# A change to a kernel

A Trainium2 kernel in raw Bass. Each change is traced through the code before it is run; then its result is given, and at the end why.

## The inputs

From the reference program:

~~~python
D_MODEL = 1024
BATCH = 1
SEQ = 512
DEPTH = 1
DEC_BATCH = 8
DEC_SEQ = 4
PAST_LEN = 4096
PAGE_SIZE = 128
RET_HEADS = 4
RET_QK_DIM = D_MODEL // 8
RET_V_DIM = D_MODEL // 4
RET_CHUNK = 128
RET_THETA = 10000.0
RET_QK = RET_HEADS * RET_QK_DIM
RET_V = RET_HEADS * RET_V_DIM
ATT_GROUPS = ((128, 1), (512, 4), (2048, 16))
N_GROUPS = 3
ATT_HEADS = 4
ATT_HEAD_DIM = 64
ROPE_DIM = ATT_HEAD_DIM // 4
ROPE_THETA = 500000.0
BAND_BLOCK = 128
ATT_W = N_GROUPS * ATT_HEADS * ATT_HEAD_DIM
ATT_OUT = ATT_HEADS * ATT_HEAD_DIM
D_FF = 2816
CONV_W = 3
EPS = 1e-6
IN_WIDTHS = (RET_QK, RET_QK, RET_V, RET_V, ATT_W, ATT_W, ATT_W, D_MODEL, D_MODEL)
D_IN = 2 * RET_QK + 2 * RET_V + 3 * ATT_W + 2 * D_MODEL
kernel_name = 'hybrid_retention_dilated_attn_convffn_step'
F32 = jnp.float32
_drawn_inputs = setup_inputs
def setup_inputs(seed: int = 0) -> dict:
    key = jax.random.key(seed)
    ks = jax.random.split(key, 24)
    nrm = jax.random.normal
    L = DEPTH
    def gain(k):
        return 1.0 + 0.02 * nrm(k, (L, D_MODEL), F32)
    def win_len(w):
        return min(w, PAST_LEN)
    return {
        'x_prompt': nrm(ks[0], (BATCH, SEQ, D_MODEL), F32),
        'x_sample': nrm(ks[1], (DEC_BATCH, DEC_SEQ, D_MODEL), F32),
        'cache_kv_g0': nrm(ks[2], (L, DEC_BATCH, win_len(ATT_GROUPS[0][0]), 2, ATT_HEADS, ATT_HEAD_DIM), F32),
        'cache_kv_g1': nrm(ks[3], (L, DEC_BATCH, win_len(ATT_GROUPS[1][0]), 2, ATT_HEADS, ATT_HEAD_DIM), F32),
        'cache_kv_g2': nrm(ks[4], (L, DEC_BATCH, win_len(ATT_GROUPS[2][0]), 2, ATT_HEADS, ATT_HEAD_DIM), F32),
        'state_ret': 0.5 * nrm(ks[5], (L, DEC_BATCH, RET_HEADS, RET_QK_DIM, RET_V_DIM), F32),
        'state_conv': nrm(ks[6], (L, DEC_BATCH, CONV_W - 1, 2 * D_FF), F32),
        'norm_mix_pre': gain(ks[7]),
        'w_in': nrm(ks[8], (L, D_MODEL, D_IN), F32) * D_MODEL ** -0.5,
        'w_branch_ret': nrm(ks[9], (L, RET_V, D_MODEL), F32) * RET_V ** -0.5,
        'w_branch_attn': nrm(ks[10], (L, ATT_OUT, D_MODEL), F32) * ATT_OUT ** -0.5,
        'w_out': nrm(ks[11], (L, D_MODEL, D_MODEL), F32) * D_MODEL ** -0.5,
        'norm_mix_post': gain(ks[12]),
        'norm_ffn_pre': gain(ks[13]),
        'w_ffn_up': nrm(ks[14], (L, D_MODEL, 2 * D_FF), F32) * D_MODEL ** -0.5,
        'conv_w': nrm(ks[15], (L, CONV_W, 2 * D_FF), F32) * CONV_W ** -0.5,
        'conv_b': 0.02 * nrm(ks[16], (L, 2 * D_FF), F32),
        'w_ffn_down': nrm(ks[17], (L, D_FF, D_MODEL), F32) * D_FF ** -0.5,
        'norm_ffn_post': gain(ks[18]),
    }
def setup_inputs(seed=0):
    import zlib
    import numpy as np
    out = dict(_drawn_inputs(seed))
    spreads = {}
    factors = {'norm_mix_post': 3.51, 'norm_ffn_pre': 2.754, 'conv_b': 3.427, 'norm_ffn_post': 5.004}
    for name, (base, spread) in spreads.items():
        noise = np.random.default_rng([zlib.crc32(name.encode()), seed]).standard_normal(out[name].shape)
        drawn = base * np.exp(spread * noise) if base else spread * noise
        out[name] = __import__('jax').numpy.asarray(drawn.astype(out[name].dtype))
    for name, factor in factors.items():
        out[name] = (out[name] * factor).astype(out[name].dtype)
    return out
~~~

## The kernel

This version passes the check below. Parts that the changes do not touch are left out, as marked.

~~~python
import itertools
import math
from contextlib import ExitStack
import numpy as np
import concourse.bass as bass
from concourse import mybir
D = 1024
KT = D // 128
SEQ = 512
NB = 8
DT = 4
TS = NB * DT
NTOK = SEQ + TS
# ... lines 14 to 17 left out
GROUPS = ((128, 1), (512, 4), (2048, 16))
NG, AH, HD = 3, 4, 64
# ... lines 20 to 24 left out
S_RET, S_ATT, S_RG, S_GB, S_GA, S_BA = 0, 16, 34, 42, 58, 66
# ... lines 26 to 30 left out
BLOCKS = ([(S_RET + 4 * n, 4, 2, 512) for n in range(4)] + [(S_ATT + 4 * n, 4, 2, 512) for n in range(4)]
# ... lines 32 to 37 left out
ROOTS = {key: n + 1 for n, key in enumerate((("m", 0), ("m", 1), ("h", 0), ("h", 1), ("m", 2), ("h", 2), ("m", 3), ("h", 3), ("m", 4), ("h", 4)))}
HEAD_COLS = {0: slice(0, 128), 1: slice(128, 256), 4: slice(256, 288), 2: slice(288, 416), 3: slice(416, 544)}
UP_HALVES = ((0, 288), (288, 256))
def rows(i):
    return 128 if i < 4 else TS
def cols(i):
    return slice(128 * i, 128 * i + rows(i))
def band_blocks(qb):
    return range(max(qb - 1, 0), qb + 1)
def score_width(qb):
# ... lines 48 to 54 stand in the diff
assert sum(PIECES_RG) + sum(PIECES_GB) == 48
def psum_uses():
    order = []
    for i in range(TILES):
        for half in range(2):
            order.append((("x", i, half), 5 + (2 * i + half) % 3))
    turned = lambda b: [(("t", b, i), 5 + i % 3) for i in range(TILES)]
    order += turned(BLK_RQ) + turned(BLK_RK)
    for c in range(4):
# ... lines 64 to 79 left out
    order += [(("st",), 4), (("sn",), 5), (("o", 7), 4), (("sp",), 6), (("spn",), 4), (("sv",), 7), (("so",), 5)]
    order += [(("ba", n, half), 5 + (2 * n + half) % 3) for n in range(KT) for half in range(2)]
    order.append((("os",), 5))
    for p, i in enumerate(NORM_ORDER):
# ... lines 84 to 87 left out
    for key, bank in order:
        out[key] = (bank, seen.get(bank, 0))
        seen[bank] = seen.get(bank, 0) + 1
# ... lines 91 to 93 left out
SPLIT_NO = {k: n for n, k in enumerate(SPLIT_KEYS)}
CA_FIELDS = (("ident", 128), ("acos", TILES * 16), ("asin", TILES * 16), ("amask", MASK_AT[4]), ("ms0", 128), ("mnew", NG * 32), ("hsel", 4))
CR_FIELDS = (("rcos", TILES * 64), ("rsin", TILES * 128), ("decT", RH * 128), ("qdec", RH * 128), ("kdec", RH),
             ("decTs", RH * 32), ("qdecs", RH * 32), ("kdecs", RH), ("kown", NB))
# ... lines 98 to 105 left out
def constant_tables():
# ... lines 107 to 114 left out
    pos[4, :TS] = PAST + np.arange(TS) % DT
# ... lines 116 to 127 left out
    for qb in range(4):
# ... lines 129 to 131 left out
        at_ = 4 * q + r
        masks += [np.where(j >= at_ if kb < qb else j <= at_, 0.0, NEG) for kb in band_blocks(qb)]
# ... lines 134 to 155 left out
    put(cr, CR_AT, "kown", (np.arange(3 * TS) % TS // 4)[:, None] == np.arange(NB)[None])
# ... lines 157 to 160 left out
GAMMA_STEP = [float(x) for x in np.exp(log_decay() * DT)]
def build_layer(nc, a, o):
    F, R = mybir.dt.float32, mybir.dt.float32r
# ... lines 164 to 166 left out
    def sb(name, at, shape, dt=F):
        return nc.alloc_sbuf_tensor_at(name, shape, dt, offset=base + 4 * at)
    T1h = sb("T1h", 0, [128, KT, NTOK], R)
    T1l = sb("T1l", 4352, [128, KT, NTOK], R)
    T1s = sb("T1s", 8704, [128, KT, TS])
    assert 8704 + KT * TS <= 8960
# ... lines 173 to 179 left out
    STAT = CONVP + 8 * FT
# ... lines 181 to 189 left out
    assert CR_N <= 2304
    X = (STAT + 144 + 7) // 8 * 8
    ATT = X + 17168
    SCR = ATT + 10368
    END = (229368 - base) // 4
    assert SCR + 7936 <= END, (SCR, END)
    cr_t = sb("cr", X, [128, CR_N])
    QT = X + 2304
# ... lines 198 to 200 left out
    V0 = QT + 6912
    vt = sb("v", V0, [128, 4, D])
    vs = sb("v_s", V0 + 4096, [128, D])
    RBq = sb("rope_q", V0 + 5120, [128, TILES, 512])
    assert V0 + 7680 <= ATT
    aqT = sb("aqT", ATT, [128, 6, NTOK])
    akT = sb("akT", ATT + 3264, [128, 6, NTOK])
    av = sb("av", ATT + 6528, [128, 4, 768])
    avs = sb("av_s", ATT + 9600, [128, 768])
    xin = sb("xin", ATT, [128, TILES, D])
    gpre = sb("gpre", ATT + 5120, [128, D])
    xn = sb("xn", ATT + 6144, [128, 2, D])
    junk = sb("junk", ATT + 8192, [128, D])
    rjunk = sb("rjunk", 8960, [128, DV])
    at = SCR
# ... lines 216 to 225 left out
    qm = sb("qm", at, [128, 2, NB, 32]); at += 512
    km = sb("km", at, [128, NB, 128], R); at += 1024
    PTs = sb("PTs", at, [128, RH, 32]); at += 128
    assert at <= END, (at, END)
    rTh = sb("rTh", X, [128, KT, NTOK], R)
    rTl = sb("rTl", X + 4352, [128, KT, NTOK], R)
    assert X + 8704 <= V0
    oT = (sb("oT0", SCR + 5760, [128, 4, NTOK]), sb("oT1", SCR, [128, 4, NTOK]))
    assert SCR + 5760 + 4 * NTOK <= END
    gt = sb("gt", V0 + 5120, [128, 4, NTOK])
    assert V0 + 5120 + 4 * NTOK <= V0 + 7680
    mixr = sb("mixr", V0, [128, KT, NTOK])
    gexp = sb("gexp", V0 + 5120, [128, NTOK])
    at = SCR
    sc = sb("sc", at, [128, 2, 512]); at += 1024
    pT = sb("pT", at, [128, 2, 512]); at += 1024
    qbc = [sb(f"qbc{n}", SCR + 2176 + 512 * n, [128, 2, 256]) for n in range(3)]
    assert 4 * NTOK <= 2176 and 2176 + 1536 <= 3840
    at = SCR + 3840
    kvk = sb("kvk", at, [128, 3, 2, 256]); at += 1536
    sTk = sb("sTk", at, [128, NG, 128]); at += 384
    aoh = sb("aoh", at, [128, 2, NTOK], R); at += 2 * NTOK
    aol = sb("aol", at, [128, 2, NTOK], R); at += 2 * NTOK
# ... lines 249 to 256 stand in the diff
    pad1 = sb("pad1", at, [128, 2, 1024]); at += 2048
    pnew = sb("pnew", at, [128, NG, 128]); at += 384
    qbd = [sb(f"qbd{g}", place, [128, 2, 128]) for g, place in enumerate((8704, 8960, V0 + 7424))]
    assert V0 + 5120 + 4 * NTOK <= V0 + 7424
    osel = sb("osel", at, [128, 4, HD]); at += 256
    orow = sb("orow", at, [128, HD]); at += 64
    aosf = sb("aosf", at, [128, 2, 32]); at += 64
    assert at <= SCR + 3840
    MT = ATT
    mTh = sb("mTh", MT, [128, KT, NTOK], R)
    mTl = sb("mTl", MT + 4352, [128, KT, NTOK], R)
    mTs = sb("mTs", MT + 8704, [128, KT, TS])
    mtmp = sb("mtmp", SCR, [128, 3, NTOK])
    xo = sb("xo", X, [128, TILES, D])
    xr = sb("xr", X + 5120, [128, TILES, D])
    gpost = sb("gpost", X + 10240, [128, D])
    gffn = sb("gffn", X + 11264, [128, D])
    tmpn = sb("tmpn", SCR + 1200, [128, 2, D])
    hn = sb("hn", SCR + 3248, [128, 2, D])
    njunk = sb("njunk", SCR + 5296, [128, D])
    out_split = [sb(f"out_split{n}", 2 * SLOT * n, [128, 2, SLOT], R) for n in range(4)]
    apart_hi = {S_OUT + 4: sb("apart_hi0", ATT + 9216, [128, SLOT], R), S_OUT + 6: sb("apart_hi1", X + 12288, [128, SLOT], R),
                S_OUT + 7: sb("apart_hi2", X + 13312, [128, SLOT], R)}
    apart_lo = {S_OUT + 4: sb("apart_lo0", SCR + 6912, [128, SLOT], R), S_OUT + 6: sb("apart_lo1", X + 14336, [128, SLOT], R),
                S_OUT + 7: sb("apart_lo2", X + 15360, [128, SLOT], R)}
    assert SCR + 6912 + SLOT <= END and ATT + 9216 + SLOT <= SCR
    fTh = sb("fTh", X + 5120, [128, FT * NTOK], R)
    fTl = sb("fTl", X + 17088, [128, FT * NTOK], R)
    fTs = sb("fTs", X + 29056, [128, FT * TS])
    U0 = X + 30464
    UW = 2 + SEQ + NB * 6
# ... lines 288 to 292 left out
    assert U0 + 3376 + 68 * FT <= END
# ... lines 294 to 297 left out
    assert U0 + 2048 <= U0 + 6 * UW
# ... lines 299 to 308 left out
    def sem(name):
        return ctx.enter_context(nc.semaphore(name))
    w_raw = [sem(f"w_raw{n}") for n in range(2)]
    w_hi, w_lo, w_used, w_seen = sem("w_hi"), sem("w_lo"), sem("w_used"), sem("w_seen")
    b_full = sem("b_full")
    b_free = [sem(f"b_free{i}") for i in range(TILES)]
    a_free = [sem(f"a_free{n}") for n in range(2)]
# ... lines 316 to 323 left out
    act_step, dve_step, pool_step = sem("act_step"), sem("dve_step"), sem("pool_step")
# ... lines 325 to 330 left out
    s1_out = [sem(f"s1_out{n}") for n in range(4)]
    on_sq, rt_ready, os_first = sem("on_sq"), sem("rt_ready"), sem("os_first")
    o_ready = sem("o_ready")
    e_ready, r_ready, r_hi, r_lo = sem("e_ready"), sem("r_ready"), sem("r_hi"), sem("r_lo")
    k_out, av_out = sem("k_out"), sem("av_out")
    qs_out = sem("qs_out")
    state_out_done = sem("state_out_done")
    windows_moved = sem("windows_moved")
# ... lines 339 to 345 stand in the diff
    s_max, s_exp, o_row, os_hi, os_lo = (sem(n) for n in ("s_max", "s_exp", "o_row", "os_hi", "os_lo"))
    branch_done = sem("branch_done")
    mix_sum, mix_hi, mix_lo = sem("mix_sum"), sem("mix_hi"), sem("mix_lo")
    n_sq, n_rt, x2_ready, h_ready = sem("n_sq"), sem("n_rt"), sem("x2_ready"), sem("h_ready")
    u_evac = [sem(f"u_evac{n}") for n in range(2)]
    conv_done, tail_done, head_ready, conv_tap = sem("conv_done"), sem("tail_done"), sem("head_ready"), sem("conv_tap")
    gelu_done, f_done, f_hi, f_lo = sem("gelu_done"), sem("f_done"), sem("f_hi"), sem("f_lo")
    half_sq, half_bias, x_scaled = sem("half_sq"), sem("half_bias"), sem("x_scaled")
# ... lines 354 to 373 left out
    w_dram, kv_dram = a["weights"], [a[f"cache_kv_g{g}"] for g in range(NG)]
# ... lines 375 to 379 left out
    def _(sp):
# ... lines 381 to 401 left out
        def move(g, b, piece, pieces):
            n = (GROUPS[g][0] - DT) * 512 // pieces
            inner = {0: 1, 1: 1, 2: 7}[g]
            flat = lambda t: t[0, bass.ds(b, 1)].rearrange("a w c h d -> (a w c h d)")
            cut = lambda t, at_: flat(t)[at_ + n * piece:at_ + n * piece + n].rearrange("(e r c) -> e r c", e=16, r=inner)
            sp.dma_start(cut(o[f"s_kv_g{g}"], 0), cut(kv_dram[g], DT * 512)).then_inc(windows_moved, 16)
        def load_beside_moves(first, b0):
            with sp.Fori(0, NB // 2) as it:
                for e in range(5):
                    load(it * 10 + (first + 2 * e))
# ... lines 412 to 421 left out
        load_beside_moves(S_UP + 2, NB // 2)
        with sp.Fori(0, (NSLOT - S_UP - 42) // 2) as it:
            load(it * 2 + (S_UP + 42))
        sp.wait_ge(k_out, 16 * (NG + 2))
        sp.wait_ge(av_out, 16 * (NG + 1))
        for g in range(NG):
            W = GROUPS[g][0]
            for which in range(2):
                sp.dma_start(o[f"s_kv_g{g}"][0, :, W - DT:W, which].rearrange("b t h d -> b t (h d)"),
                             new_kv_dram[:, which, 256 * g:256 * g + 256].rearrange("(b t) n -> b t n", b=NB)
                             ).then_inc(windows_moved, 16)
        sp.wait_ge(windows_moved, 16 * (NB * (8 + 2 + 1) + 2 * NG))
        for p, i in enumerate(LAST_ORDER):
# ... lines 435 to 441 left out
    def _(pool):
# ... lines 443 to 464 left out
        def store_prompt(which, g, prompt, signal):
            order = "(p n) h d -> p n (h d)" if which and g else "(n p) h d -> p n (h d)"
            dst = o[f"p_kv_g{g}"][0, 0, :, which].rearrange(order, p=128)
            pool.dma_start(dst, prompt[:, 4 - min(GROUPS[g][0], SEQ) // 128:4]).then_inc(signal, 16)
        pool.wait_ge(w_used, 2)
# ... lines 470 to 474 left out
        for c in range(4):
# ... lines 476 to 493 left out
            nc.gpsimd.tensor_tensor(km[0:3 * TS], ks3[0:3 * TS].bitcast(F).unsqueeze(1).broadcast_to([3 * TS, NB, 128]),
                                    crv("kown")[0:3 * TS].unsqueeze(2).broadcast_to([3 * TS, NB, 128]), ALU.mult
                                    ).then_inc(km_ready, 1)
            if c >= 1:
# ... lines 498 to 500 left out
                elif c == 2:
# ... lines 502 to 518 left out
        for g in range(NG):
            store_prompt(1, g, av[:, 0:4, 256 * g:256 * g + 256], av_out)
        pool.dma_start(new_kv_dram[:, 1, :], avs[0:TS, :]).then_inc(av_out, 16)
# ... lines 522 to 524 left out
        def load_piece(n):
            b, g, t = n // 6, n // 2 % NG, 2 * (n % 2)
            if n >= 3:
                pool.wait_ge(s_step, n - 2)
            if g == 0:
                pool.dma_start(kvk[:, n % 3, 0, :], kv_dram[0][0, b, :, 0].rearrange("n h d -> n (h d)")
                               ).then_inc(kk_in[n % 3], 16)
            else:
                src = kv_dram[g][0, b].rearrange("(n r) c h d -> n r c (h d)", r=GROUPS[g][1])[:, t:t + 2, 0]
# ... lines 534 to 537 left out
        pool.wait_ge(k_out, 16 * (NG + 2))
        for n in range(3):
            load_piece(n)
        for g in range(NG):
            last = nc.gpsimd.memset(qbd[g][:], 0.0)
        step(last)
        for g in range(NG):
            for hp in range(2):
                for par in range(2):
                    dst = qbd[g][64 * par:64 * par + 64, hp, :].rearrange("p (n h) -> p n h", h=4)[:, :, 2 * hp + par]
                    last = nc.gpsimd.tensor_copy(dst, aqT[64 * par:64 * par + 64, 2 * g + hp, SEQ:NTOK])
# ... lines 549 to 576 stand in the diff
            r = rows(i)
            pool.dma_start(xr[0:r, i, :], a["x_prompt"][0, 128 * i:128 * i + 128, :] if i < 4 else
                           a["x_sample"].rearrange("b t d -> (b t) d")).then_inc(x_again[i], 16)
        pool.wait_ge(w_raw[1], 16 * ((S_OUT + 5) // 2 + 1))
        load_residual(4)
        pool.dma_start(gpost[:], a["norm_mix_post"].broadcast_to([128, D])).then_inc(g2_in, 16)
        pool.wait_ge(w_raw[0], 16 * ((S_OUT + 6) // 2 + 1))
        load_residual(0)
        pool.dma_start(gffn[:], a["norm_ffn_pre"].broadcast_to([128, D])).then_inc(g2_in, 16)
        for i in (1, 2, 3):
            load_residual(i)
        pool.wait_ge(w_used, S_UP)
# ... lines 589 to 613 left out
        pool.wait_ge(k_out, 16 * (NG + 2))
        pool.wait_ge(av_out, 16 * (NG + 1))
# ... lines 616 to 618 left out
    def _(act):
# ... lines 620 to 624 left out
        def w_split(s):
            act.wait_ge(w_raw[s % 2], 16 * (s // 2 + 1))
            if S_OUT <= s <= S_OUT + 4:
                act.wait_ge(w_used, S_BA)
            elif s in (S_OUT + 5, S_UP):
                act.wait_ge(w_used, S_BA + (1 if s == S_UP else 2))
            elif s in (S_OUT + 6, S_OUT + 7):
                act.wait_ge(mix_sum, KT)
            elif s >= 2:
                act.wait_ge(w_used, s - 1)
# ... lines 635 to 644 left out
        def tile_end(bi, i):
            if i == 3:
                act.wait_ge(w_used, sum(BLOCKS[bi][:2]))
            else:
                act.wait_ge(b_full, 4 * bi + (2, 3, 4, 0, 1)[i])
        def sample_rows(b, width, dst, scales):
            quarter = width // 4
            ends, at_ = [], 0
            for w, scale in scales:
                at_ += w
                ends.append((at_, scale))
# ... lines 656 to 660 left out
        def evac_block(bi, dst, sample_dst, scales):
            tile_end(bi, 4)
            sample_rows(P[4], BLOCKS[bi][3], sample_dst, scales).then_inc(b_free[4], 1)
            for i in range(4):
                tile_end(bi, i)
                at_ = 0
                for w, scale in scales:
                    ins = nc.scalar.activation(dst(i)[:, at_:at_ + w], P[i][:, at_:at_ + w], ACT.Copy, scale=scale)
                    at_ += w
                ins.then_inc(b_free[i], 1)
        def turn_evac(bi):
            for i in range(TILES):
# ... lines 673 to 677 left out
                elif bi == BLK_RK:
                    parts = ((kT, 0, 0, 4),)
                elif bi == BLK_AQ:
                    parts = ((aqT, 0, 0, 4),)
                elif bi == BLK_AQK:
# ... lines 683 to 702 left out
        def roots(bi, x, junk_, at_, squared, rooted):
            act.wait_ge(half_bias, 2)
            for p, i in enumerate(LAST_ORDER):
# ... lines 706 to 712 left out
                nc.scalar.activation(junk_[0:r, 0:512], src, ACT.Square, accum_out=ss_n[0:r, at_ + i:at_ + i + 1]
                                     ).then_inc(squared, 1)
                act.wait_ge(squared, p + 1)
                nc.scalar.activation(rt_n[0:r, at_ + i:at_ + i + 1], ss_n[0:r, at_ + i:at_ + i + 1], ACT.Sqrt, scale=1.0 / D,
# ... lines 717 to 719 left out
        for i in range(TILES + 1):
# ... lines 721 to 729 left out
            if i:
                for half in range(2):
                    split_evac(("x", i - 1, half), T1h, T1s, 4 * half, i - 1)
            if i == 2:
                w_split(1)
        dests = {
# ... lines 736 to 739 left out
            BLK_AQ: (lambda i: RBq[:, i, :], ((512, HD ** -0.5),)),
            BLK_AQK: (lambda i: RBq[:, i, :], ((256, HD ** -0.5), (256, 1.0))),
# ... lines 742 to 780 left out
        for bi in range(BLK_OUT):
            first, n = BLOCKS[bi][:2]
            for s in range(n - 1):
                w_split(first + s + 2)
# ... lines 785 to 809 left out
            w_split(first + n + 1)
# ... lines 811 to 823 left out
        act.wait_ge(k_out, 16 * (NG + 2))
        for s in range(8):
# ... lines 826 to 830 left out
            act.wait_ge(w_used, S_RG + s + 1)
# ... lines 832 to 862 left out
        for s in range(16):
# ... lines 864 to 868 left out
            elif n:
                attended_hi(n - 1)
            w_split(S_GB + s + 2)
            if s % 2 == 0:
                act.wait_ge(w_used, S_GB + s + 1)
                if n:
                    act.wait_ge(a_free[1], 4 + n)
                nc.scalar.activation(gexp[:, 0:HALF], P[0][:, 0:HALF], ACT.Tanh, scale=0.5)
                nc.scalar.activation(gexp[:, HALF:NTOK], P[1][:, 0:HALF], ACT.Tanh, scale=0.5).then_inc(a_free[0], 1)
        def sample_exp():
            act.wait_ge(s_max, 1)
            nc.scalar.activation(srow[:], srow[:], ACT.Exp, bias=nm[:, 0:1], accum_out=den[:, 0:1]).then_inc(s_exp, 1)
        def sample_turned():
# ... lines 882 to 884 left out
            nc.scalar.activation(pad0[:].rearrange("p (q r) -> p q r", q=4)[:, :, 0:16], q4[:, :, 0:16], ACT.Copy)
            nc.scalar.activation(pad0[:].rearrange("p (q r) -> p q r", q=4)[:, :, 48:64], q4[:, :, 16:32], ACT.Copy)
            for g in range(2):
                src = b[:, 128 * (g + 1):128 * (g + 2)].rearrange("p (q j h) -> p q j h", q=4, j=8)
                dst = pad1[:, g, :].rearrange("p (q r) -> p q r", q=4)
# ... lines 890 to 894 left out
        def sample_attended():
            b = filled(act, ("so",))
            src = b[0:HD, 0:128].rearrange("p (n h) -> p n h", h=4)
            for h in range(AH):
                last = nc.scalar.activation(aosf[64 * (h % 2):64 * (h % 2) + 64, h // 2, :], src[:, :, h], ACT.Copy)
            last.then_inc(bank_free[USES[("so",)][0]], 1)
            emptied(act, ("so",))
            nc.scalar.activation(aoh[:, :, SEQ:NTOK], aosf[:], ACT.Copy).then_inc(os_hi, 1)
        for n in range(KT):
            if n == 0:
# ... lines 905 to 917 stand in the diff
            nc.scalar.activation(mTs[:, n, :], mtmp[:, n % 3, SEQ:NTOK], ACT.Copy, scale=0.5).then_inc(mix_hi, 1)
        for n in range(KT):
            if n in (1, 3, 5, 7):
                w_split(S_OUT + n // 2)
            if n:
                mix_high(n - 1)
        mix_high(KT - 1)
        def out_evac(i):
# ... lines 926 to 978 left out
        def hidden_hi(p):
            for half in range(2):
                split_evac(("h2", NORM_ORDER[p], half), T1h, None, 4 * half, NORM_ORDER[p])
# ... lines 982 to 997 left out
        def columns(at, n, j):
            q, t1 = n % 2, 2 * n + j + 1
            act.wait_ge(w_used, at * 2 + (S_UP + t1))
# ... lines 1001 to 1012 left out
        def product_hi(at, n):
# ... lines 1014 to 1016 left out
            place = (lambda x, w: bass.ds(x, w)) if not isinstance(at, int) else (lambda x, w: slice(x, x + w))
            nc.scalar.activation(fTh[:, place(at_f, SEQ)], cb[:, 0, 0:SEQ], ACT.Copy)
            nc.scalar.activation(fTh[:, place(at_f + SEQ, TS)].rearrange("p (b t) -> p b t", t=4), samp, ACT.Copy)
            nc.scalar.activation(fTs[:, place(at_s, TS)].rearrange("p (b t) -> p b t", t=4), samp, ACT.Copy
# ... lines 1021 to 1037 left out
        first, n = BLOCKS[BLK_DN][:2]
        for s in range(2 * n):
# ... lines 1040 to 1046 left out
            if first + s + 2 < NSLOT:
                w_split(first + s + 2)
        roots(BLK_DN + 1, fo, fjunk, 10, y_sq, y_rt)
    @block.tensor
    def _(pe):
        mm = nc.tensor.matmul
# ... lines 1053 to 1057 left out
        def turn(key, srcs, n, m=128):
            b, full = open_bank(key)
            for k, src in enumerate(srcs):
                last = nc.tensor.transpose(b[0:m, k * n:(k + 1) * n], src, ident[0:n, 0:n])
            last.then_inc(full, 1)
        def b_block(bi, Th, Tl, Ts, between=None, ready=None, operand=None, tail=1, ahead=0):
            first, n, per, w = BLOCKS[bi]
            quarter = w // 4
            def part(i, k, slot, kk):
# ... lines 1067 to 1074 left out
                one = mm(P[i][:, 0:w], xh, Wh, start=st, stop=False)
                mm(P[i][:, 0:w], xh, Wl, start=False, stop=False)
                return one, mm(P[i][:, 0:w], xl, Wh, start=False, stop=sp_)
            def sample_part(s):
                slot = first + s
# ... lines 1080 to 1088 left out
                for kk in range(per):
                    k = s * per + kk
                    for j in range(4):
                        at_ = kk * w + quarter * j
                        made.append(mm(P[4][32 * j:32 * j + TS, 0:quarter], Ts(k), wraw[:, slot % 2, at_:at_ + quarter],
# ... lines 1094 to 1096 left out
            for s in range(n):
                slot = first + s
# ... lines 1099 to 1130 left out
                if late:
                    made = [one for both in pair for one in sample_part(both)]
                    made[0].then_inc(w_used, 1)
                    made[-1].then_inc(w_seen, len(pair))
                else:
                    if pair:
                        ones[0].then_inc(w_seen, len(pair) + (ahead if s + 2 >= n else 0))
                    last.then_inc(w_used, tail if s == n - 1 else 1)
# ... lines 1139 to 1141 left out
        def a_tile(slot, Th, Tl, kt, banks, mid=None, w0=0):
            for half in range(2):
                if half and mid:
                    mid()
                dst = P[banks + half][:, 0:HALF]
                c = slice(HALF * half, HALF * half + HALF)
                for k in range(kt):
                    cut = slice(w0 + 128 * k, w0 + 128 * k + 128)
                    Wh, Wl = whi[:, slot % 2, cut], wlo[:, slot % 2, cut]
                    mm(dst, Wh, Th[:, k, c], start=k == 0, stop=False)
                    mm(dst, Wh, Tl[:, k, c], start=False, stop=False)
                    last = mm(dst, Wl, Th[:, k, c], start=False, stop=k == kt - 1)
            return last
        pe.wait_ge(ident_in, 16)
        def turn_wide(key, src, i, par):
            for half in range(2):
                turn((key, i, half), [src[0:rows(i), par, 128 * k:128 * k + 128] for k in range(4 * half, 4 * half + 4)],
# ... lines 1159 to 1162 left out
        T1 = (lambda k, c: T1h[:, k, c], lambda k, c: T1l[:, k, c], lambda k: T1s[:, k, :])
        T1_by_class = (lambda k, c: T1h[:, k, c.start // 128:SEQ:4], lambda k, c: T1l[:, k, c.start // 128:SEQ:4], T1[2])
        def turn_block(bi):
            src = RBk if bi == BLK_RK else RBq
            for i in range(TILES):
                pe.wait_ge(rope_done, 5 * ROPE_BLOCKS.index(bi) + i + 1)
                turn(("t", bi, i), [src[0:rows(i), i, 128 * k:128 * k + 128] for k in range(4)], rows(i))
        def scores(c):
# ... lines 1171 to 1174 left out
            for h in range(RH):
                last = mm(b[:, 128 * h:128 * h + 128], kT[:, h, cols(c)], qT[:, h, cols(c)], start=True, stop=True)
            last.then_inc(full, 1)
            if c == 0:
                b, full = open_bank(("Ss",))
                for h in range(RH):
                    last = mm(b[0:TS, 32 * h:32 * h + 32], kT[:, h, SEQ:NTOK], qT[:, h, SEQ:NTOK], start=True, stop=True)
                last.then_inc(full, 1)
        def outputs(c):
# ... lines 1184 to 1187 left out
            for j in range(2):
                b, full = open_bank(("O", c, j))
                for e in range(2):
                    h = 2 * j + e
                    dst = b[:, DV * e:DV * e + DV]
                    last = mm(dst, PT[:, h, :], vt[:, c, DV * h:DV * h + DV], start=True, stop=c == 0)
                    if c:
                        last = mm(dst, qd[:, h, :], state[:, h, :], start=False, stop=True)
                last.then_inc(full, 1)
        def updates(c, j):
            pe.wait_ge(kd_ready, c + 1)
            b, full = open_bank(("U", c, j))
            for e in range(2):
                h = 2 * j + e
                last = mm(b[:, DV * e:DV * e + DV], kd[:, 128 * h:128 * h + 128], vt[:, c, DV * h:DV * h + DV],
                          start=True, stop=True)
            last.then_inc(full, 1)
        def retention_part(c, s):
# ... lines 1206 to 1209 left out
            elif s == 1:
# ... lines 1211 to 1214 left out
            elif s == 2:
# ... lines 1216 to 1218 left out
        def sample_head(h):
            emptied(pe, ("Ss",))
            ob, ofull = open_bank(("Os", h))
            mm(ob[0:TS, 0:DV], PTs[0:TS, h, :], vs[0:TS, DV * h:DV * h + DV], start=True, stop=False)
            pe.wait_ge(qm_ready, h + 1)
            for e in range(2):
                for p in range(4):
                    if e == 0:
                        pe.wait_ge(s0_in[p], 16 * (h + 1))
                    last = mm(ob[32 * p:32 * p + TS, 0:DV], qm[:, h % 2, 2 * p + e, :], S0[:, p, e, :],
# ... lines 1229 to 1233 left out
        def sample_states(h, pairs):
            for p in pairs:
                b, full = open_bank(("Us", h, p))
                for e in range(2):
                    last = mm(b[:, DV * e:DV * e + DV], km[0:3 * TS, 2 * p + e, :], vs3[0:3 * TS, :], start=True, stop=True)
# ... lines 1239 to 1246 left out
        for bi in range(BLK_OUT):
            def between(s, bi=bi):
# ... lines 1249 to 1252 left out
                elif bi == BLK_AV2 and s == 0:
# ... lines 1254 to 1256 left out
        def turn_outputs(g, i):
# ... lines 1258 to 1260 left out
            turn(("r", g, i), [src[:, 128 * (4 * g + k):128 * (4 * g + k) + 128] for k in range(4)], r)
        for s in range(8):
# ... lines 1263 to 1266 left out
            else:
                pe.wait_ge(a_free[s % 2], s // 2)
            a_tile(S_RG + s, T1h, T1l, KT, 2 * (s % 2), (lambda s=s: turn_outputs(s // 2, 4)) if s in (1, 3) else None
                   ).then_inc(w_used, 1)
# ... lines 1271 to 1274 left out
        def att_scores(n):
# ... lines 1276 to 1278 left out
            for g in (1, 2):
                for r in range(4):
                    for e in range(2):
                        half = slice(64 * e, 64 * e + 64)
                        mm(banks[e][0][32 * r:32 * r + 32, deep * (g - 1):deep * g],
                           aqT[half, 2 * g + hp, 128 * qb + 32 * r:128 * qb + 32 * r + 32], akT[half, 2 * g + hp, r:128 * (qb + 1):4],
                           start=True, stop=True)
            first = band_blocks(qb)[0]
            for e in range(2):
                half = slice(64 * e, 64 * e + 64)
                mm(banks[e][0][:, 2 * deep:score_width(qb)], aqT[half, hp, tile], akT[half, hp, 128 * first:tile.stop],
                   start=True, stop=True).then_inc(banks[e][1], 1)
        def att_turn(n):
            qb = n // 2
            deep = 32 * (qb + 1)
            for e in range(2):
# ... lines 1295 to 1298 left out
                for k in range(len(band_blocks(qb))):
                    at_ = 2 * deep + 128 * k
                    last = nc.tensor.transpose(b[:, 256 + 128 * k:384 + 128 * k], sc[:, e, at_:at_ + 128], ident)
                last.then_inc(full, 1)
        def att_values(n):
# ... lines 1304 to 1308 left out
            for k, kb in enumerate(band_blocks(qb)):
                for e in range(2):
                    h = 64 * (2 * hp + e)
                    mm(b[64 * e:64 * e + 64, 0:128], av[:, kb, h:h + 64], pT[:, e, 256 + 128 * k:384 + 128 * k],
                       start=k == 0, stop=False)
            for g in (1, 2):
                for r in range(4):
                    for e in range(2):
                        h = 256 * g + 64 * (2 * hp + e)
                        at_ = 128 * (g - 1) + 32 * r
                        last = mm(b[64 * e:64 * e + 64, 32 * r:32 * r + 32], av[0:deep, r, h:h + 64],
                                  pT[0:deep, e, at_:at_ + 32], start=False, stop=g == 2 and r == 3)
# ... lines 1321 to 1325 left out
        for s in range(16):
            slot, n = S_GB + s, s // 2
# ... lines 1328 to 1338 left out
            pe.wait_ge(a_free[s % 2], 4 + n)
            if s % 2 == 0:
                a_tile(slot, T1h, T1l, KT, 0, middle).then_inc(w_used, 1)
            else:
                a_tile(slot, rTh, rTl, KT, 2, middle).then_inc(w_used, 1)
        def sample_scores():
            pe.wait_ge(s_step, 48)
            turn(("st",), [sTk[:, g, :] for g in range(NG)], 128)
            pe.wait_ge(qbd_ready, 1)
            b, full = open_bank(("sn",))
            for g in range(NG):
                for hp in range(2):
                    last = mm(b[:, 32 * g:32 * g + 32], qbd[g][:, hp, :], akT[:, 2 * g + hp, SEQ:NTOK], start=hp == 0, stop=hp == 1)
            last.then_inc(full, 1)
        def sample_turn():
            pe.wait_ge(s_probs, 1)
            turn(("sp",), [srow[:, g, 0:128] for g in range(NG)], 128)
            turn(("spn",), [srow[:, g, 128:160] for g in range(NG)], 128, 32)
        def sample_values(e, g):
            if e == 0 and g == 0:
                emptied(pe, ("sp",))
# ... lines 1360 to 1387 stand in the diff
            elif n == 1:
# ... lines 1389 to 1405 stand in the diff
            for half in range(2):
                b, full = open_bank(("ba", n, half))
                dst = b[:, 0:HALF]
                c = slice(HALF * half, HALF * half + HALF)
                for k in range(2):
                    cut = slice(w0 + 128 * k, w0 + 128 * k + 128)
                    Wh, Wl = whi[:, slot % 2, cut], wlo[:, slot % 2, cut]
                    mm(dst, Wh, aoh[:, k, c], start=k == 0, stop=False)
                    mm(dst, Wh, aol[:, k, c], start=False, stop=False)
                    last = mm(dst, Wl, aoh[:, k, c], start=False, stop=k == 1)
                last.then_inc(full, 1)
        def branch_slot_done(n):
            emptied(pe, ("ba", n, 1))
            pe.sem_inc(w_used, 1)
        def out_sample(bi, s, b):
            first, n, per, w = BLOCKS[bi]
            slot, quarter = first + s, w // 4
            pe.wait_ge(w_raw[slot % 2], 16 * (slot // 2 + 1))
            for kk in range(per):
                k = s * per + kk
                for j in range(4):
                    at_ = kk * w + quarter * j
                    last = mm(b[32 * j:32 * j + TS, 0:quarter], mTs[:, k, :], wraw[:, slot % 2, at_:at_ + quarter],
                              start=k == 0, stop=k == n * per - 1)
            return last
        def out_tile(bi, i, s, seen=0, full=False):
            first, n, per, w = BLOCKS[bi]
            hi, lo = w_halves(first + s)
            for kk in range(per):
                k = s * per + kk
                Wh, Wl = hi[:, kk * w:(kk + 1) * w], lo[:, kk * w:(kk + 1) * w]
                one = mm(P[i][:, 0:w], mTh[:, k, cols(i)], Wh, start=k == 0, stop=False)
# ... lines 1438 to 1441 left out
                mm(P[i][:, 0:w], mTh[:, k, cols(i)], Wl, start=False, stop=False)
                last = mm(P[i][:, 0:w], mTl[:, k, cols(i)], Wh, start=False, stop=k == n * per - 1)
# ... lines 1444 to 1450 left out
        def out_step(s):
# ... lines 1452 to 1457 left out
            for i in range(4):
# ... lines 1459 to 1461 left out
                if s == 3:
                    if i < 3:
                        last.then_inc(b_full, 1)
                    else:
                        last.then_inc(w_used, 4)
# ... lines 1467 to 1469 left out
        pe.wait_ge(a_free[0], 16)
        pe.wait_ge(a_free[1], 16)
# ... lines 1472 to 1486 left out
        def out_rows(p, turned):
# ... lines 1488 to 1497 left out
            if i == 3:
                last.then_inc(w_used, 4)
# ... lines 1500 to 1505 left out
        def up_half(j, half):
            at_, width = UP_HALVES[half]
            dst = P[2 * j + half][:, 0:width]
            c = slice(at_, at_ + width)
            for k in range(KT):
                cut = slice(128 * k, 128 * k + 128)
                Wh, Wl = whi[:, j, cut], wlo[:, j, cut]
                mm(dst, Wh, T1h[:, k, c], start=k == 0, stop=False)
                mm(dst, Wh, T1l[:, k, c], start=False, stop=False)
                last = mm(dst, Wl, T1h[:, k, c], start=False, stop=k == KT - 1)
# ... lines 1516 to 1536 left out
        up_half(0, 1).then_inc(w_used, 1)
        up_half(1, 1).then_inc(w_used, 1)
        def up_pair(at, n):
            for j in range(2):
# ... lines 1541 to 1543 left out
                up_half(j, 1).then_inc(w_used, 1)
# ... lines 1545 to 1565 left out
    def _(dve):
# ... lines 1567 to 1621 left out
        for i in range(TILES + 1):
# ... lines 1623 to 1628 left out
            if i:
                for half in range(2):
                    split_evac(("x", i - 1, half), T1h, T1l, 4 * half, i - 1)
# ... lines 1632 to 1660 left out
        def sample_queries(h):
            if h >= 2:
                filled(dve, ("Os", h - 2))
            dst = bass.AP(qm, (h % 2) * 256, [[512, 128], [36, NB], [1, DT]])
            v.tensor_tensor(dst, qT[:, h, SEQ:NTOK].rearrange("p (b t) -> p b t", t=DT),
                            crv("qdecs", RH)[:, h, :].rearrange("p (b t) -> p b t", t=DT), ALU.mult).then_inc(qm_ready, 1)
# ... lines 1667 to 1693 left out
        for bi in range(BLK_OUT):
            first, n = BLOCKS[bi][:2]
            for s in range(n - 1):
                w_split(first + s + 2)
# ... lines 1698 to 1712 left out
            w_split(first + n + 1)
# ... lines 1714 to 1721 left out
        def sample_piece():
            n = next(pieces)
            b, g, t = n // 6, n // 2 % NG, 2 * (n % 2)
            dve.wait_ge(kk_in[n % 3], 16 * (n // 3 + 1))
            dve.wait_ge(q_in[n % 3], 16 * (n // 3 + 1))
            if n:
                dve.wait_ge(s_step, n)
            keys = kvk[:, n % 3, 0, :].unsqueeze(1).broadcast_to([128, 2, 256]) if g == 0 else kvk[:, n % 3]
            step(v.tensor_tensor(prod[:].rearrange("p (t n) -> p t n", t=2), keys, qbc[n % 3][:], ALU.mult))
            v.tensor_reduce(sTk[:, g, 16 * b + 4 * t:16 * b + 4 * t + 8], prod[:].rearrange("p (k d) -> p k d", d=HD), AX.X,
                            ALU.add).then_inc(s_step, 1)
        def gated_output(k):
# ... lines 1734 to 1736 left out
            dve.wait_ge(a_free[k % 2], k // 2 + 1)
# ... lines 1738 to 1741 left out
        for s in range(8):
# ... lines 1743 to 1748 left out
            ins.then_inc(a_free[s % 2], 1)
# ... lines 1750 to 1789 left out
        for s in range(16):
# ... lines 1791 to 1794 left out
            elif n:
                attended_lo(n - 1)
            sample_piece()
            w_split(S_GB + s + 2)
            if s % 2:
                dve.wait_ge(w_used, S_GB + s + 1)
                dve.wait_ge(a_free[0], 4 + n + 1)
                gated(n, gexp[:], 2, mixr[:, n, :], a_free[1])
            for _ in range(PIECES_GB[s] - 1):
                sample_piece()
        def sample_softmax():
            b = filled(dve, ("st",))
            v.tensor_tensor(srow[:, 0, 0:128], b[:, 0:128], cav("ms0"), ALU.add)
            v.tensor_copy(srow[:, 1:3, 0:128], b[:, 128:384].rearrange("p (g n) -> p g n", g=2)).then_inc(bank_free[4], 1)
            b = filled(dve, ("sn",))
            v.tensor_tensor(srow[:, :, 128:160], b[:, 0:96].rearrange("p (g n) -> p g n", g=NG), cav("mnew", NG), ALU.add
                            ).then_inc(bank_free[5], 1)
            emptied(dve, ("sn",))
            step(v.tensor_reduce(rden[:, 0:1], srow[:], AX.XY, ALU.max))
            v.tensor_scalar(nm[:, 0:1], rden[:, 0:1], -1.0, None, ALU.mult).then_inc(s_max, 1)
            dve.wait_ge(s_exp, 1)
            step(v.reciprocal(rden[:, 1:2], den[:, 0:1]))
            v.tensor_scalar(srow[:], srow[:], rden[:, 1:2], None, ALU.mult).then_inc(s_probs, 1)
        def sample_own_head():
            b = filled(dve, ("sv",))
            v.tensor_tensor(osel[:], b[:, 0:256].rearrange("p (h d) -> p h d", h=AH),
                            cav("hsel").unsqueeze(2).broadcast_to([128, AH, HD]), ALU.mult).then_inc(bank_free[7], 1)
            emptied(dve, ("sv",))
            v.tensor_reduce(orow[:], osel[:].rearrange("p h d -> p d h"), AX.X, ALU.add).then_inc(o_row, 1)
        def sample_attended_lo():
            dve.wait_ge(os_hi, 1)
            v.tensor_tensor(aol[:, :, SEQ:NTOK], aosf[:], aoh[:, :, SEQ:NTOK].bitcast(F), ALU.subtract).then_inc(os_lo, 1)
# ... lines 1827 to 1835 stand in the diff
            v.scalar_tensor_tensor(mTl[:, n, :], mtmp[:, p, :], 0.5, mTh[:, n, :].bitcast(F), ALU.mult, ALU.subtract
                                   ).then_inc(mix_lo, 1)
        def branch_gated(n):
            if n >= 3:
                dve.wait_ge(mix_lo, n - 2)
            for half in range(2):
                key = ("ba", n, half)
                b = filled(dve, key)
                c = slice(HALF * half, HALF * half + HALF)
# ... lines 1845 to 1849 left out
        for n in range(KT):
# ... lines 1851 to 1857 left out
        mix_low(KT - 1)
# ... lines 1859 to 1862 left out
        def scaled(out, x, i, at_, gain, signal):
            r = rows(i)
            rs = rs_n[0:r, at_ + i:at_ + i + 1]
            step(v.reciprocal(rs, rt_n[0:r, at_ + i:at_ + i + 1]))
# ... lines 1867 to 1893 left out
        def hidden_lo(p):
            for half in range(2):
                split_evac(("h2", NORM_ORDER[p], half), T1h, T1l, 4 * half, NORM_ORDER[p])
# ... lines 1897 to 1952 left out
        first, n = BLOCKS[BLK_DN][:2]
        for s in range(2 * n):
            if s == 2 * n - 1:
                half_means(2 * TILES)
            if first + s + 2 < NSLOT:
                w_split(first + s + 2)
# ... lines 1959 to 1965 left out
        for p, i in enumerate(LAST_ORDER):
# ... lines 1967 to 1979 left out
_OUTS = (("y_prompt", (1, SEQ, D)), ("y_sample", (NB, DT, D)),
         ("p_kv_g0", (1, 1, 128, 2, AH, HD)), ("p_kv_g1", (1, 1, 512, 2, AH, HD)), ("p_kv_g2", (1, 1, 512, 2, AH, HD)),
         ("p_ret", (1, 1, RH, DK, DV)), ("p_conv", (1, 1, 2, 2 * DFF)),
         ("s_kv_g0", (1, NB, 128, 2, AH, HD)), ("s_kv_g1", (1, NB, 512, 2, AH, HD)), ("s_kv_g2", (1, NB, 2048, 2, AH, HD)),
         ("s_ret", (1, NB, RH, DK, DV)), ("s_conv", (1, NB, 2, 2 * DFF)))
# ... lines 1985 to 2006 left out
def kernel(**inputs):
# ... lines 2008 to 2016 left out
    arrays["conv_state"] = np.ascontiguousarray(
        inp["state_conv"][0].reshape(NB * 2, 2 * FT, 128).transpose(2, 1, 0).reshape(128, -1))
# ... lines 2019 to 2026 left out
~~~

## The check

Each version is built for the chip and then run in the instruction-level simulator with its race detector on. The run must end, and the outputs must be finite and agree with the reference within bounds. A version can fail by a data race, a semaphore race, a deadlock, NaN or inf, wrong values, a read of memory that it has not written, or a refusal by the build. The simulator fills memory that was never written with NaN and refuses most reads of bytes that still belong to an earlier tile. The race detector takes semaphore waits and drains, with what follows from them, as order. Queue order serves between TensorE's matmuls and transposes, except in the row-tile case below; on another engine it does not order a compute instruction's write after an earlier compute instruction's read, whatever the distance. It also counts as data races, when nothing orders them, two engines on one PSUM bank and 32-partition quadrant, reads included; two matmuls from different row tiles of one tiling mode into one bank and quadrant; and two Pool instructions in which different Q7 cores both read or both write the same 16 partitions, the cores being counted from each operand's start partition. A wait on an engine's compute instruction covers its earlier compute instructions. Most reads of SBUF or PSUM bytes last written under another tensor's name are refused, padding included.

## Change 1, to the kernel above

~~~diff
--- before.py
+++ after.py
@@ -48,7 +48,7 @@
     return 64 * (qb + 1) + 128 * len(band_blocks(qb))
 MASK_AT = tuple(sum(score_width(q) for q in range(qb)) for qb in range(5))
 def value_piece(n):
-    e, g, q = n // 12, n % 12 // 4, n % 4
+    e, g, q = n // 8, 1 + n % 8 // 4, n % 4
     return 2 * q + e, g
 PIECES_RG = 8 * (1,)
 PIECES_GB = 8 * (3, 2)
@@ -249,8 +249,9 @@
     assert at <= SCR + 7936
     prod = sb("prod", X + 8704, [128, 512])
     sga = sb("sga", X, [128, KT, NTOK])
-    kvv = (sb("kvv0", X + 4352, [128, 3, DT, 256]), sb("kvv1", V0 + 4352, [128, 3, DT, 256]),
-           sb("kvv2", ATT + 6528, [128, 3, DT, 256]))
+    kvv = [sb(f"kvv{n}", place, [128, 3, DT, 256]) for n, place in enumerate((ATT, X + 4352, V0 + 4352, ATT + 6528))]
+    kvw = [sb(f"kvw{b}", SCR + 3840 + 256 * b if b < 6 else X + 8288 + 256 * (b - 6), [128, 256]) for b in range(NB)]
+    assert SCR + 3840 + 6 * 256 <= SCR + 5376 and X + 7808 + NG * 160 <= X + 8288 and X + 8800 <= V0
     srow = sb("srow", X + 7808, [128, NG, 160])
     at = SCR
     pad0 = sb("pad0", at, [128, 256]); at += 256
@@ -339,7 +340,8 @@
     maxed, exped, probs = sem("maxed"), sem("exped"), sem("probs")
     o_hi = sem("o_hi")
     kk_in = [sem(f"kk_in{n}") for n in range(3)]
-    kv_in = [sem(f"kv_in{n}") for n in range(9)]
+    kv_in = [sem(f"kv_in{n}") for n in range(12)]
+    kw_in = [sem(f"kw_in{e}") for e in range(2)]
     q_in = [sem(f"q_in{n}") for n in range(3)]
     s_step, pads_ready, qbd_ready, v_used, s_probs = (sem("s_step"), sem("pads_ready"), sem("qbd_ready"),
                                                      sem("v_used"), sem("s_probs"))
@@ -549,28 +551,36 @@
         last.then_inc(qbd_ready, 1)
         for n in range(3, 48):
             load_piece(n)
-        pool.wait_ge(av_out, 16 * (NG + 1))
-        pool.wait_ge(w_used, S_GA)
         def load_values(n):
             b, g = value_piece(n)
-            if n >= 9:
-                pool.wait_ge(v_used, n - 8)
-            elif n == 3:
-                pool.wait_ge(a_free[1], 12)
-            place = kvv[n % 9 // 3][:, n % 3]
-            if g == 0:
-                pool.dma_start(place[:, 0, :], kv_dram[0][0, b, :, 1].rearrange("n h d -> n (h d)")
-                               ).then_inc(kv_in[n % 9], 16)
-            else:
-                src = kv_dram[g][0, b].rearrange("(n r) c h d -> n r c (h d)", r=GROUPS[g][1])[:, 0:DT, 1]
-                pool.dma_start(place, src).then_inc(kv_in[n % 9], 16)
-        for n in range(6):
+            if n >= 12:
+                pool.wait_ge(v_used, n - 11)
+            src = kv_dram[g][0, b].rearrange("(n r) c h d -> n r c (h d)", r=GROUPS[g][1])[:, 0:DT, 1]
+            pool.dma_start(kvv[n % 12 // 3][:, n % 3], src).then_inc(kv_in[n % 12], 16)
+        def load_near_values(e):
+            for q in range(4):
+                b = 2 * q + e
+                pool.dma_start(kvw[b][:], kv_dram[0][0, b, :, 1].rearrange("n h d -> n (h d)")).then_inc(kw_in[e], 16)
+        pool.wait_ge(w_used, S_GB + 15)
+        for n in range(3):
+            load_values(n)
+        pool.wait_ge(s_step, 48)
+        load_near_values(0)
+        pool.wait_ge(w_used, S_GB + 16)
+        for n in range(3, 6):
+            load_values(n)
+        pool.wait_ge(a_free[1], 12)
+        for n in range(6, 9):
             load_values(n)
         pool.wait_ge(qbd_ready, 1)
+        pool.wait_ge(av_out, 16 * (NG + 1))
         filled(pool, ("o", 7))
         nc.gpsimd.memset(pad0[:], 0.0).then_inc(pads_ready, 1)
         nc.gpsimd.memset(pad1[:], 0.0).then_inc(pads_ready, 1)
-        for n in range(6, 24):
+        for n in range(9, 12):
+            load_values(n)
+        load_near_values(1)
+        for n in range(12, 16):
             load_values(n)
         pool.wait_ge(mix_lo, KT)
         def load_residual(i):
@@ -905,13 +915,13 @@
                 turned_probs(7)
             elif n == 1:
                 attended_hi(7)
+            if n in (0, 1, 6):
+                {0: sample_exp, 1: sample_turned, 6: sample_attended}[n]()
             w_split(S_GA + n + 2)
             act.wait_ge(w_used, S_GA + n + 1)
             p = n % 2
             nc.scalar.activation(sga[:, n, 0:HALF], P[2 * p][:, 0:HALF], ACT.Tanh, scale=0.5)
             nc.scalar.activation(sga[:, n, HALF:NTOK], P[2 * p + 1][:, 0:HALF], ACT.Tanh, scale=0.5).then_inc(a_free[p], 1)
-            if n in (0, 1, 6):
-                {0: sample_exp, 1: sample_turned, 6: sample_attended}[n]()
         def mix_high(n):
             act.wait_ge(mix_sum, n + 1)
             nc.scalar.activation(mTh[:, n, :], mtmp[:, n % 3, :], ACT.Copy, scale=0.5)
@@ -1360,28 +1370,40 @@
                 emptied(pe, ("spn",))
                 open_bank(("sv",))
             b, full = P[7], bank_full[7]
-            first = 12 * e + 4 * g
+            first = 8 * e + 4 * (g - 1)
             rows_of = lambda q: b[32 * q:32 * q + 32, 0:256]
-            place = lambda n: kvv[n % 9 // 3][:, n % 3]
-            for q in range(4):
-                n = first + q
-                pe.wait_ge(kv_in[n % 9], 16 * (n // 9 + 1))
-            for t in range(DT if g else 1):
+            if g == 0:
+                pe.wait_ge(kw_in[e], 64)
                 for q in range(4):
-                    bb, n = 2 * q + e, first + q
-                    if g:
+                    bb = 2 * q + e
+                    last = mm(rows_of(q), pad0[:, 32 * bb:32 * bb + 32], kvw[bb][:], start=e == 0, stop=False)
+            else:
+                for q in range(4):
+                    n = first + q
+                    pe.wait_ge(kv_in[n % 12], 16 * (n // 12 + 1))
+                for t in range(DT):
+                    for q in range(4):
+                        bb, n = 2 * q + e, first + q
                         at_ = 32 * (4 * bb + t)
-                        last = mm(rows_of(q), pad1[:, g - 1, at_:at_ + 32], place(n)[:, t, :], start=False, stop=False)
-                    else:
-                        last = mm(rows_of(q), pad0[:, 32 * bb:32 * bb + 32], place(n)[:, 0, :], start=e == 0, stop=False)
-                    if t == (DT - 1 if g else 0):
-                        last.then_inc(v_used, 1)
+                        last = mm(rows_of(q), pad1[:, g - 1, at_:at_ + 32], kvv[n % 12 // 3][:, n % 3, t, :], start=False, stop=False)
+                        if t == DT - 1:
+                            last.then_inc(v_used, 1)
             if e == 1 and g == NG - 1:
                 for gg in range(NG):
                     for q in range(4):
                         last = mm(rows_of(q), pnew[0:TS, gg, 32 * q:32 * q + 32], avs[0:TS, 256 * gg:256 * gg + 256],
                                   start=False, stop=gg == 2)
                 last.then_inc(full, 1)
+        def ga_middle(n):
+            if n == 0:
+                sample_scores()
+            elif n == 1:
+                sample_turn()
+            elif n in (2, 3):
+                sample_values(0, 2 * (n - 2))
+            elif n == 6:
+                pe.wait_ge(o_row, 1)
+                turn(("so",), [orow[:, :]], 128, HD)
         for n in range(KT):
             if n == 0:
                 att_turn(7)
@@ -1389,17 +1411,9 @@
                 att_values(7)
             pe.wait_ge(w_lo, S_GA + n + 1)
             pe.wait_ge(a_free[n % 2], 12 + n // 2)
-            a_tile(S_GA + n, T1h, T1l, KT, 2 * (n % 2)).then_inc(w_used, 1)
-            if n == 0:
-                sample_scores()
-            elif n == 1:
-                sample_turn()
-            elif n < 6:
-                for e, g in (((0, 0), (0, 1)), ((0, 2), (1, 0)), ((1, 1),), ((1, 2),))[n - 2]:
-                    sample_values(e, g)
-            elif n == 6:
-                pe.wait_ge(o_row, 1)
-                turn(("so",), [orow[:, :]], 128, HD)
+            a_tile(S_GA + n, T1h, T1l, KT, 2 * (n % 2), (lambda n=n: ga_middle(n))).then_inc(w_used, 1)
+            for e, g in {2: ((0, 1),), 3: ((1, 0),), 4: ((1, 1),), 5: ((1, 2),)}.get(n, ()):
+                sample_values(e, g)
         def branch(n):
             slot, w0 = S_BA + n // 4, BA_W * (n % 4)
             pe.wait_ge(w_lo, slot + 1)
@@ -1827,9 +1841,12 @@
         for n in range(KT):
             if n == 1:
                 attended_lo(7)
+            if n == 0:
+                sample_softmax()
+            elif n == 6:
+                sample_own_head()
+                sample_attended_lo()
             w_split(S_GA + n + 2)
-            if n in (0, 5, 6):
-                {0: sample_softmax, 5: sample_own_head, 6: sample_attended_lo}[n]()
         def mix_low(n):
             p = n % 3
             dve.wait_ge(mix_hi, n + 1)
~~~

### Trace

1. The diff, in order:
   - `value_piece` now covers only g = 1, 2, giving 16 pieces.
   - `kvv` becomes four buffers, the new one at `ATT`. `kvw[b]` is new, 256 words each: b < 6 at SCR+3840, b = 6, 7 at X+8288 and X+8544.
   - `kv_in` grows to 12 semaphores, and `kw_in` has 2.
   - Pool's value loads are reordered, with other waits.
   - Act moves the sample stages ahead of `w_split`.
   - PE's `sample_values` is recut, and `ga_middle` runs between the halves of `a_tile`.
   - DVE moves its sample stages ahead of `w_split`, with own head at n = 6.

2. Piece arithmetic. n = 0..3 is (e0,g1), 4..7 is (e0,g2), 8..11 is (e1,g1) and 12..15 is (e1,g2). PE has `first = 8 * e + 4 * (g - 1)` = 0, 4, 8, 12, which agrees. Piece 12 reuses slot 0 after `v_used` 1, which is PE's last matmul on piece 0; piece 15 waits for 4. PE waits `kv_in[n % 12]` for 16 in the first round and 32 for pieces 12..15. Each first-round wait precedes the matmul whose increment admits the refill, so no increments mix. `kw_in[e]` gets four DMAs, and the wait of 64 is their full total. These counts close.

3. Could the new stage order deadlock?
   - GA n=0: PE starts the tile, whose splits came from GB s = 14. The middle turns `st` and fills `sn` with matmuls. DVE's softmax posts `s_max`, Act's `sample_exp` answers, and DVE posts `s_probs`. All of this precedes `w_split(S_GA+2)`, which needs only tile 0.
   - n=1: PE runs `att_values(7)` in bank 4, which softmax released. Its middle waits on `s_probs` and on bank 4 being emptied; Act's `attended_hi(7)` and DVE's `attended_lo(7)` come first on their queues. `sample_turned` precedes Act's split.
   - n=2: the middle takes values (0,0), then (0,1); n=3 takes (0,2), then (1,0). Pieces up to 11 and both near sets are issued by Pool after `filled(pool, ("o", 7))`, which PE met at n=1.
   - n=5: pieces 12..15 need `v_used` 1..4, from n=2. `sv` is filled.
   - n=6: DVE's own head posts `o_row`, PE turns `so`, Act posts `os_hi`, and DVE takes the low part. Tile 6 was split at n=4.
   
   No cycle appears.

4. Banks and accumulation. `mid` runs after half 0 has stopped and before half 1 starts, in other banks. The sample group opens in bank 7 with `start=e == 0` at g = 0, (0,0) comes first, and the four q occupy separate quadrants. Later matmuls do not start, so nothing clears the partial sums.

5. Is `kvw` safe on `kvk` and `rTl`? `kvk` is SCR+3840..5376, exactly the six buffers. `pool.wait_ge(s_step, 48)` covers the last reduce and its earlier product. `kvw[6]` is X+8288..8544, inside `rTl` k = 7 (X+8160..8704), and PE reads that in GB s = 15. Pool issues this load before waiting for S_GB+16. But DVE at s = 15 does `dve.wait_ge(w_used, S_GB + s + 1)` and then its second `sample_piece()`. The pieces total 8 + 8·5 = 48, so that one is number 48. `s_step` 48 therefore implies S_GB+16, and the suspicion closes. `kvw[7]` also touches `prod` at X+8704..8800; the same semaphore covers the last read. `srow` ends at X+8288.

6. The other old places. Pieces 3..5 on `rTl` X+4352..7424 wait for S_GB+16. Pieces 6..8 on V0+4352..7424 include `gexp`, whose last reader posts `a_free[1]` 12, and that is waited. Pieces 9..11 on `av` (ATT+6528..9600) come after `av_out` and the filled `o` 7. PE reads `kvv0` before it issues the branches, and `mTh` is written at ATT only after `mix_sum`.

7. The new place at ATT holds 3·4·256 = 3072 words, ATT..ATT+3072. `aqT` is ATT..ATT+3264 with row pitch 544. The sample columns of row 0 are ATT+512..544, and of row 4 ATT+2688..2720; both are inside. `akT` begins at 3264 and is untouched. PE's prompt readers are `att_scores`. The placement of `att_scores(7)` in the GB loop is left out; with GA n=0 opening on `att_turn(7)`, slot 14 would be covered by `w_used` S_GB+15. That question rests on unseen lines and carries no finding.

8. The other printed reader is Pool's `last = nc.gpsimd.tensor_copy(dst, aqT[64 * par:..., 2 * g + hp, SEQ:NTOK])`, followed by `last.then_inc(qbd_ready, 1)`. Does anything order these reads before the DMA into `kvv[0]`? Pool then issues `load_piece(3..47)`, waits `w_used` S_GB+15, and issues `load_values(0..2)`. `pool.wait_ge(qbd_ready, 1)` stands only after pieces 6..8. In the old code the early loads went to X and V0, so that late wait was harmless.

9. Could another wait carry it?
   - `w_used` comes from PE, whose printed wait on `qbd_ready` is in `sample_scores`, now in GA tile 0, after S_GB+15.
   - `s_step` comes from DVE, which in `sample_piece` waits `kk_in`, `q_in` and its own steps: DMA completions, not Pool's copies.
   - `step(last)` guards only the memsets, before the copies.
   
   The Trainium skill's sequencer section has engine instructions queued while control work goes on, so a DMA issued later from that sequencer is no proof that a queued read has ended. The checker likewise refuses queue order as cover for a write after a compute instruction's read on Pool. In practice dozens of DMAs lie between, so values would be right, but the pair (g=0 copies, piece 0 write) has no printed edge. Lines left out in `load_piece` and the GB loops could hold one; none printed does.

10. Weighing. Counts, banks, stage order and the `kvw` overlap close. The remaining fault is the DMA write at ATT over the sample columns of `aqT`, read by Pool's copies with the `qbd_ready` wait placed too late. It is unordered on every schedule, and the forecast is a data race report, with some doubt over how DMA issue after Pool work is counted.

Verdict before the run: it fails with a data race (chance of passing: 33 in 100).

### Result

The version failed with a data race.

~~~text
RaceCondition: Single-core race (core 0)
WRITE(kvv0_105) without proper synchronization with prior op READ(aqT_65) which is Pool instruction #89, but this WRITE is only synchronized with Pool instructions through #88. The current op is SDMA packets on SWDGE queue 0 (qPoolDynamic) engines 0,1,2,3,4,5,6,7,8,9,10,11,12,13,14,15 (#140 on engine 0).
Prior Instruction I-809 :  PL TensorCopy wait:S[pool_step]>=13 out=[dt.float32@qbd0_121_set:[[256, 64], [4, 32]]] in=[dt.float32@aqT_65_set+512:[[3264, 64], [1, 32]]] 
Current Instruction I-957 :  PL DMACopy wait:S[w_used]>=57 out=[dt.float32@kvv0_105_set:[[3072, 128], [256, 4], [1, 256]]] in=[dt.float32@in_cache_kv_g1_set+256:[[512, 512], [1, 1], [1, 256]]] queue=qPoolDynamic mode=Copy oob_is_err=True cce_op=AluOpType.bypass single_packet=False ant_dge_precooked=False  update:S[kv_in0]+=16
~~~

## Trying a fix

Step 8 found this: READ `aqT_65` is a Pool `tensor_copy` into `qbd0`, WRITE `kvv0_105` is piece 0's DMA, which waits only for `w_used` 57, that is `S_GB + 15`. The existing wait on `qbd_ready` must move ahead of pieces 0..2.

~~~diff
--- before.py
+++ after.py
@@ -562,4 +562,5 @@
                 b = 2 * q + e
                 pool.dma_start(kvw[b][:], kv_dram[0][0, b, :, 1].rearrange("n h d -> n (h d)")).then_inc(kw_in[e], 16)
+        pool.wait_ge(qbd_ready, 1)
         pool.wait_ge(w_used, S_GB + 15)
         for n in range(3):
@@ -573,5 +574,4 @@
         for n in range(6, 9):
             load_values(n)
-        pool.wait_ge(qbd_ready, 1)
         pool.wait_ge(av_out, 16 * (NG + 1))
         filled(pool, ("o", 7))
~~~

`qbd_ready` is posted by the last of the `aqT` copies, so the moved wait covers all of them before any write at `ATT`. Pool has already issued those copies, so no cycle or changed count arises. The risk left is a hidden second race: the left-out place of `att_scores(7)` decides whether `w_used` 57 covers PE's prompt reads of `aqT`. It likely does, and the other overlaps checked close. Chance of passing: 75 in 100.

The patched version passed the check.

The run confirms that ordering the `aqT` copies before piece 0 cures the fault; the patched version was not run on a chip. The cause's "must move" is too strong: a second wait ahead of piece 0, with the old one left in place, would order the same pair. The pass also shows that in the simulator PE's reads of `aqT` are ordered before piece 0, which the forecast had to guess from left-out lines; it does not show that `w_used` 57 is the wait that covers them. The patch gives up only the chance that value loads overlap these copies.

## Why change 1 failed

The deciding rule is the check's: on Pool, queue order does not order a write after an earlier compute instruction's read, whatever the distance. A wait on the last copy's `qbd_ready` covers the earlier copies, so the moved wait is real order. Before the change, the value loads ahead of that wait went to X+4352 and V0+4352, away from `aqT`.

Harm on a chip is unclear. The Trainium skill's GPSIMD page says consecutive Pool instructions are no barrier between Q7 cores, yet 45 calls of `load_piece` and many waits lie between, so an overlap is unlikely.

The trace in hindsight. The forecast was right, by the right cause: steps 8 and 9 decided it.

Step 3 is false in "pieces up to 11 and both near sets are issued by Pool after `filled(pool, ("o", 7))`": only pieces 9..11 of those and `load_near_values(1)` come after it; pieces 0..8 and `load_near_values(0)` come before. Its finding of no cycle stands, as the patched version shows.

Step 7 rested on left-out lines for the place of `att_scores(7)`, and step 9 allowed that unseen lines might hold an edge. The message settles step 9: there was none. The pass settles step 7 for the simulator. The trace named no second fault, and the patched version showed none.

To carry over. When a load's destination moves onto a buffer that a compute instruction of the same Pool queue read earlier, check that a wait on that reader's semaphore, another wait that follows from the read's end, or an explicit drain comes before the first load that overlaps the bytes read, and not merely later in the same sequence.
